# A change to a kernel

A Trainium2 kernel in Tile. Each change is traced through the code before it is run; then its result is given, and at the end why.

## The inputs

From the reference program:

~~~python
D_MODEL = 1024
BATCH = 1
SEQ = 256
DEPTH = 2
N_MEM = 256
D_MIX = D_MODEL
CONV_HEADS = 4
CONV_DIM = D_MIX // 4
CONV_WIDTH = 3
REC_HEADS = 4
REC_DIM = D_MIX // 2
REC_HEAD_DIM = REC_DIM // REC_HEADS
REC_EXPAND = 128
REC_FDIM = REC_HEADS * REC_EXPAND
CHUNK = 64
POOL_DIM = D_MIX - CONV_DIM - REC_DIM
POOL_WINDOWS = (2, 4, 8, 16)
POOL_GROUP = POOL_DIM // len(POOL_WINDOWS)
D_IN = 3 * CONV_DIM + 2 * REC_FDIM + 2 * REC_DIM + POOL_DIM
CA_HEADS = 4
CA_HEAD_DIM = D_MODEL // CA_HEADS
D_FF = 2816
ALPHA = (2.0 * DEPTH) ** 0.25
BETA = (8.0 * DEPTH) ** -0.25
LN_EPS = 1e-5
RMS_EPS = 1e-6
HEAD_DIM = 64
ROPE_THETA = 10000.0
EPS = 1e-6
Q_BLOCK = 128
A_HEADS = 4
MOBA_BLOCK = 256
MOBA_TOPK = 3
B_HEADS = 8
B_KV_HEADS = 2
WINDOW = 128
C_HEADS = 4
C_HALF = HEAD_DIM // 2
N_BRANCH = 3
CONV_W = 3
A_W = A_HEADS * HEAD_DIM
B_QW = B_HEADS * HEAD_DIM
B_KVW = B_KV_HEADS * HEAD_DIM
C_W = C_HEADS * HEAD_DIM
IN_COLS = sum(IN_SIZES)
_drawn_inputs = setup_inputs
def setup_inputs(seed=0):
    out = dict(first_inputs(seed))
    for name, value in second_inputs(seed + 1).items():
        if name != "x":
            out[name + "_2"] = value
    return out
def setup_inputs(seed=0):
    import zlib
    import numpy as np
    out = dict(_drawn_inputs(seed))
    spreads = {}
    factors = {'rec_norm_g': 8.0,
     'pool_scale': 8.0,
     'attn_norm_2': 2.759,
     'qn_a_2': 8.0,
     'kn_a_2': 8.0,
     'qn_b_2': 8.0,
     'kn_b_2': 8.0,
     'sinks_2': 5.985,
     'qn_c_2': 6.21,
     'kn_c_2': 5.924,
     'lam_k1_2': 6.246,
     'subln_2': 4.83,
     'mlp_norm_2': 3.692,
     'conv_b_2': 6.39}
    for name, (base, spread) in spreads.items():
        noise = np.random.default_rng([zlib.crc32(name.encode()), seed]).standard_normal(out[name].shape)
        drawn = base * np.exp(spread * noise) if base else spread * noise
        out[name] = __import__('jax').numpy.asarray(drawn.astype(out[name].dtype))
    for name, factor in factors.items():
        out[name] = (out[name] * factor).astype(out[name].dtype)
    return out
~~~

## The kernel

This version passes the check below. Parts that the changes do not touch are left out, as marked.

~~~python
from contextlib import ExitStack
import numpy as np
import concourse.bass as bass
import concourse.tile as tile
from concourse import mybir
from concourse.masks import make_identity
F32 = mybir.dt.float32
F32R = mybir.dt.float32r
U8 = mybir.dt.uint8
AF = mybir.ActivationFunctionType
OP = mybir.AluOpType
AX = mybir.AxisListType
PSUM = bass.MemoryType.PSUM
D = 1024
DEPTH = 2
DFF = 2816
NC_FF = DFF // 256
ALPHA = (2.0 * DEPTH) ** 0.25
POOL_WINDOWS = (2, 4, 8, 16)
FFN_DEPTH, MLP_DEPTH = 3, 4
LEVELS = (1, 2, 4, 8, 16)
NEG = -1.0e30
LAM_INIT = [0.8 - 0.6 * float(np.exp(-0.3 * i)) for i in range(DEPTH)]
MIX_ORDER = (0, 1, 6, 7, 2, 3, 4, 5)
def _slabs(w, kts=None):
    k, n = w.shape
    kts = list(range(k // 128)) if kts is None else list(kts)
    t = w.reshape(k // 128, 128, n // 512, 512)[kts]
    t = t.reshape(len(kts) // 2, 2, 128, n // 512, 512).transpose(3, 0, 2, 1, 4)
    return t.reshape(-1, 128, 1024)
def _slabs256(w):
    return w.reshape(2, 4, 128, 256).transpose(0, 2, 1, 3).reshape(2, 128, 1024)
def _ffn_order(depth):
    order = [("G", c) for c in range(depth)]
    for c in range(NC_FF):
        order.append(("D", c))
        if c + depth < NC_FF:
            order.append(("G", c + depth))
    return order
def _ffn_slabs(gate, up, down, depth):
    k = gate.shape[0]
    both = np.concatenate([gate.reshape(k, NC_FF, 1, 256), up.reshape(k, NC_FF, 1, 256)], axis=2)
    g = _slabs(both.reshape(k, NC_FF * 512)).reshape(NC_FF, 4, 128, 1024)
    d = down.reshape(NC_FF, 2, 128, 1024)
    return np.concatenate([(g if kind == "G" else d)[c] for kind, c in _ffn_order(depth)], axis=0)
def _qb_perm():
    cols = []
    for j in range(4):
        for h in (j, 4 + j):
            cols.extend(range(64 * h, 64 * h + 64))
    return np.array(cols)
# ... lines 52 to 86 left out
    def cols(v):
        return np.swapaxes(v.reshape(DEPTH, -1, 128), 1, 2)
# ... lines 89 to 101 left out
    def sw(v):
        h = v.shape[1] // 2
        return np.concatenate([v[:, h:], v[:, :h]], axis=1)
# ... lines 105 to 129 left out
    def rope(dim):
        inv = 1.0 / (f(10000.0) ** (np.arange(0, dim, 2, dtype=f) / f(dim)))
        ang = np.arange(256, dtype=f)[:, None] * inv.astype(f)[None, :]
        c, s = np.cos(ang).astype(f), np.sin(ang).astype(f)
        return np.concatenate([c, c], axis=1), np.concatenate([-s, s], axis=1)
# ... lines 135 to 140 left out
class Chain:
    def __init__(self, kern, gen):
        self.k, self.gen, self.ready, self.done = kern, gen, kern.t, False
    def step(self):
        k = self.k
# ... lines 146 to 148 left out
        except StopIteration:
            d, self.done = None, True
        if d is None or self.done:
            self.ready = max(k.mark, k.t)
        elif isinstance(d, At):
            self.ready = max(d, k.t)
        elif isinstance(d, float):
            self.ready = k.t + d
        else:
            self.ready = max(k.t, k.when[d.tensor.name])
        k.mark = outer
class Seg:
    def __init__(self, units, deps=None, post=None):
        self.units, self.deps, self.post = units, deps, post
class Engine:
    def __init__(self, kern, key, eng):
        self.k, self.key, self.eng = kern, key, eng
    def __getattr__(self, name):
        fn = getattr(self.eng, name)
        def call(*args, **kw):
            r = fn(*args, **kw)
            self.k.issued(self.key, name, [a for a in list(args) + list(kw.values()) if hasattr(a, "tensor")],
                          kw.get("accum_out") is not None)
            return r
        return call
class Engines:
    def __init__(self, kern, nc):
        self.tensor = Engine(kern, "pe", nc.tensor)
        self.scalar = Engine(kern, "act", nc.scalar)
        self.vector = Engine(kern, "dve", nc.vector)
        self.gpsimd = Engine(kern, "pool", nc.gpsimd)
        self.sync = Engine(kern, "sp", nc.sync)
class Kernel:
    LAG = 3
    RAW = 4
    SLACK = 0.6
    SLOTS = 42
    LATENCY = {"pe": 0.25, "act": 0.25, "dve": 0.2, "pool": 0.25}
    def __init__(self, ctx, tc, ins, out, nblocks, debug=None):
        self.tc, self.ins, self.out = tc, ins, out
        self.raw_nc = tc.nc
        self.nc = Engines(self, tc.nc)
        self.debug = debug
        self.nblocks = nblocks
        self.small = ctx.enter_context(tc.tile_pool(name="small", bufs=1))
        self.big = ctx.enter_context(tc.tile_pool(name="big", bufs=self.SLOTS))
        self.mid = ctx.enter_context(tc.tile_pool(name="mid", bufs=12))
        self.banks = ctx.enter_context(tc.tile_pool(name="banks", bufs=8, space=PSUM))
        ctx.enter_context(tc.manual_schedule())
        self.mark = 0.0
        self.free = dict.fromkeys(("pe", "act", "dve", "pool", "sp", "dma"), 0.0)
        self.when = {}
        self.read = {}
        self.by = {}
        self.psum = set()
        self.chains = []
        self.raw = {}
        self.blk = {}
        self.uses = {}
        self.nload = 0
        self.nprep = 0
        self.live = 0
        self.ring = 12
        self.nblk = 0
        self.used = 0
        self.half = ([], [])
        self.pos = [0, 0]
        self.ends = []
        self.todo = None
    def b4(self, name, dtype=F32):
        return self.big.tile([128, 1024], dtype, tag="b", name=name)
    def k2(self, name, dtype=F32):
        return self.mid.tile([128, 512], dtype, tag="m", name=name)
    def tiny(self, shape, name, bufs=2, dtype=F32, tag=None):
        return self.small.tile(shape, dtype, tag=tag or name, name=name, bufs=bufs)
    def bank(self, name):
        t = self.banks.tile([128, 512], F32, tag="p", name=name)
        self.psum.add(t.tensor.name)
        return t
    @property
    def t(self):
        return self.free["pe"]
    @t.setter
    def t(self, v):
        self.free["pe"] = v
    def issued(self, key, name, aps, accum):
        names = [a.tensor.name for a in aps]
        start = self.free[key]
        if name == "dma_start":
            start = max(self.free["dma"], self.t, self.when.get(names[1], 0.0))
            size = 4e-6 * float(np.prod(aps[0].shape))
            self.free["dma"] = start + size / 0.33
            end = start + 2.0 + size / 0.33
            self.when[names[0]] = end
            return
        for n in names:
            if self.by.get(n) != key:
                start = max(start, self.when.get(n, 0.0))
        start = max(start, self.read.get(names[0], 0.0))
        size = max(int(np.prod(a.shape[1:])) for a in aps)
        ptr = sum(1 for a in aps[1:] if int(np.prod(a.shape[1:])) == 1) if size > 1 else 0
        if key == "pe":
            n = int(np.prod(aps[2].shape[1:])) if name == "matmul" else 256
            if name == "matmul" and aps[1].dtype == F32:
                n *= 4
            dur = 0.0026 + n / 2400.0
        elif key == "act":
            dur = (size + 80) / 1200.0 + 0.093 * (ptr + accum)
        elif key == "dve":
            fast = name in ("tensor_scalar", "tensor_copy") and names[1] not in self.psum
            cyc = size * (0.5 if fast else 8.0 if name == "reciprocal" else 1.0)
            dur = (cyc + 68 + 62 * ptr) / 960.0
        else:
            dur = 0.3 + 0.165 * size
        end = start + dur
        self.free[key] = end
        for n in names[1:]:
            self.read[n] = max(end, self.read.get(n, 0.0))
        end += self.LATENCY[key]
        self.when[names[0]] = max(end, self.when.get(names[0], 0.0))
        self.by[names[0]] = key
        self.mark = max(self.mark, end)
    def load_more(self, most=None):
        while self.nload < min(self.nblocks, most or self.nprep + self.RAW):
            n = self.nload
            self.raw[n] = self.b4("raw")
            self.nc.sync.dma_start(self.raw[n], self.ins["w_stream"][n])
            self.nload += 1
    def prep_one(self):
# ... lines 278 to 281 left out
        raw = self.raw.pop(n)
        for e in ("act", "dve"):
            self.free[e] = max(self.free[e], self.t - 1.0)
        mark = self.mark
        nc.scalar.activation(hi, raw, AF.Copy)
# ... lines 287 to 292 left out
    def prep_more(self):
        while self.nprep < self.nblocks and self.live < self.ring:
            spare = self.nprep - self.used
            if spare >= 5 and self.free["dve"] > self.t + 0.3:
                break
            self.prep_one()
    def take(self, k):
        b = list(range(self.nblk, self.nblk + k))
        self.nblk += k
        return b
    def spawn(self, gen):
        c = Chain(self, gen)
        self.chains.append(c)
        return c
    def pump(self, slack=0.0):
        again, any_ = True, False
        while again:
            again = False
            for c in list(self.chains):
                while not c.done and c.ready + slack <= self.t:
                    c.step()
                    again = any_ = True
                if c.done and c in self.chains:
                    self.chains.remove(c)
        self.prep_more()
        return any_
    def idle(self, until=None):
        nxt = [c.ready for c in self.chains]
        if until is not None:
            nxt.append(until)
        assert nxt, ("nothing left to wait for", self.pos, self.live, self.ring, self.nprep, self.nblocks)
        self.t = max(self.t + 0.01, min(nxt))
        self.pump()
    def finish(self, c):
        while not c.done:
            self.idle()
    def run(self, hf, seg):
# ... lines 330 to 333 left out
        for i, (b, off, n, xf, out, start, stop) in enumerate(seg.units):
            while b not in self.blk:
                self.prep_one()
            self.used = max(self.used, b + 1)
            hi, lo = self.blk[b]
            xh, xl = xf()
            o = out()
            nc.tensor.matmul(o, xh, hi[:, off:off + n], start=start, stop=False)
            nc.tensor.matmul(o, xl, hi[:, off:off + n], start=False, stop=False)
            nc.tensor.matmul(o, xh, lo[:, off:off + n], start=False, stop=stop)
            if last[b] == i:
                self.uses[b] = self.uses.get(b, 0) + 1
                if self.uses[b] == 2:
                    del self.blk[b]
                    self.live -= 1
            if seg.post and i == len(seg.units) - 1:
                seg.post()
            self.pump(self.SLACK)
    def target(self):
        left = self.ends[self.pos[0]] - self.pos[0]
        return self.LAG if left <= self.LAG else 1
    def phase(self, a, b, free=False):
        assert len(a) == len(b)
        end = len(self.half[0]) + len(a)
        if free:
            end += 99
        self.ends.extend([end] * len(a))
        self.half[0].extend(a)
        self.half[1].extend(b)
    def peek(self, hf):
        while self.pos[hf] >= len(self.half[hf]):
            if self.todo is None or hf == 1:
                return None
            if next(self.todo, None) is None:
                self.todo = None
        return self.half[hf][self.pos[hf]]
    def startable(self, hf, seg):
# ... lines 371 to 376 left out
        if b1 >= self.nprep and self.live + b1 + 1 - self.nprep > self.ring:
            return None
        while b0 >= self.nprep:
            self.prep_one()
        end = max(end, self.when[self.blk[b0][1].tensor.name])
# ... lines 382 to 384 left out
    def main(self, program):
        self.todo = program
        while True:
            self.pump(self.SLACK)
            a, b = self.peek(0), self.peek(1)
            if a is None and b is None:
# ... lines 391 to 413 left out
            def out(cell=cell):
                if "p" not in cell:
                    cell["p"] = self.bank("lin")
                return cell["p"]
# ... lines 418 to 423 left out
    def transposes(self, src, n, k=None):
        tp = self.bank("tp")
        for j in range(n):
            self.nc.tensor.transpose(tp[:, 128 * j:128 * j + 128], src(j), self.ident)
        return tp
    def split(self, xt, j0, ps, n):
        nc = self.nc
        xh = xt[:, 0, j0:j0 + n, :].rearrange("p a b -> p (a b)")
        xl = xt[:, 1, j0:j0 + n, :].rearrange("p a b -> p (a b)")
        nc.scalar.activation(xh, ps, AF.Copy)
        nc.vector.tensor_tensor(xl, ps, xh.bitcast(F32), OP.subtract)
    def split_scaled(self, xt, j0, ps, g, n):
        nc = self.nc
        y = self.k2("ys")[:, 0:128 * n]
        v = lambda a: a.rearrange("p (a b) -> p a b", a=n)
        nc.vector.tensor_tensor(v(y), v(ps), g[:, :, None].to_broadcast([128, n, 128]), OP.mult)
        xh = xt[:, 0, j0:j0 + n, :].rearrange("p a b -> p (a b)")
        xl = xt[:, 1, j0:j0 + n, :].rearrange("p a b -> p (a b)")
        nc.scalar.activation(xh, y, AF.Copy)
        nc.vector.tensor_tensor(xl, y, xh.bitcast(F32), OP.subtract)
    def new_xt(self, name):
        return [self.b4(name, F32R).rearrange("p (s k t) -> p s k t", s=2, k=4) for _ in range(2)]
    @staticmethod
    def xget(xt):
        return lambda k: (xt()[k // 4][:, 0, k % 4, :], xt()[k // 4][:, 1, k % 4, :])
    def rsqrt(self, v, n):
        self.nc.gpsimd.tensor_tensor(v, v, self.neghalf[:, :n], OP.pow)
    def to_xt(self, src, xt, q):
        tp = self.transposes(lambda j: src[:, 512 * q + 128 * j:512 * q + 128 * j + 128], 4)
        self.split(xt[q], 0, tp, 4)
    def setup(self):
        nc, ins, sm = self.nc, self.ins, self.small
# ... lines 456 to 460 left out
        self.ident = sm.tile([128, 128], F32, name="ident")
        make_identity(nc, self.ident)
        self.neghalf = sm.tile([128, 16], F32, name="neghalf")
        nc.vector.memset(self.neghalf, -0.5)
        def const(key, shape, dtype=F32):
            t = sm.tile(shape, dtype, name=key)
            nc.gpsimd.dma_start(t, ins[key])
            return t
# ... lines 469 to 471 left out
        for hf in range(2):
# ... lines 473 to 480 left out
    def consts1(self):
# ... lines 482 to 490 left out
        for l in range(DEPTH):
            c = self.small.tile([128, 12], F32, name=f"cols1{l}")
            self.nc.sync.dma_start(c, ins["cols1"][l])
            self.cols1.append(c)
        rl = self.small.tile([128, DEPTH, 4], F32, name="reclb")
# ... lines 496 to 500 left out
    def lower_bound(self, rl):
        nc = self.nc
        t = self.small.tile([128, 6, 4], F32, name="lbt")
# ... lines 504 to 516 left out
    def load_gb(self, idx):
        g, b = self.b4("lng"), self.b4("lnb")
        src = self.ins["ln_gb"]
        for t, j in ((g, 0), (b, 1)):
            self.nc.sync.dma_start(t, bass.AP(tensor=src.tensor, offset=src.offset + (2 * idx + j) * D,
                                                ap=[[0, 128], [1, D]]))
        return g, b
    def layer_norm(self, hf, banks, scale, gb, cols=None):
# ... lines 525 to 551 left out
    def feed(self, hf, src, m, cols=None):
        nc = self.nc
        xt = self.xt[hf] = self.new_xt("x")
        def out(j):
            tp = self.transposes(lambda i: src[:, 512 * j + 128 * i:512 * j + 128 * i + 128], 4)
            if cols is None:
                self.split(xt[j], 0, tp, 4)
            else:
                self.split_scaled(xt[j], 0, tp, cols[:, 4 * j:4 * j + 4], 4)
        def rest():
            yield m[1]
            out(1)
            if cols is not None:
                rs = self.rs[hf] = self.tiny([128, 1], "rs", 4)
                nc.scalar.activation(self.b4("sqx"), src, AF.Square, accum_out=rs)
                nc.vector.tensor_scalar(rs, rs, 1.0 / D, 1e-6, OP.mult, OP.add)
                self.rsqrt(rs, 1)
# ... lines 569 to 571 left out
    def then(self, hf, gen):
        self.next[hf] = [None, None]
        self.next[hf][0] = self.spawn(gen)
    def hidden(self, hf, ps, hts):
        nc = self.nc
        g = self.k2("hid")
        sg, hid = g[:, 0:256], g[:, 256:512]
        nc.scalar.activation(sg, ps[:, 0:256], AF.Silu)
        nc.vector.tensor_tensor(hid, sg, ps[:, 256:512], OP.mult)
        yield None
        tp = self.transposes(lambda j: hid[:, 128 * j:128 * j + 128], 2)
        ht = self.k2("ht", F32R).rearrange("p (s k t) -> p s k t", s=2, k=2)
        self.split(ht, 0, tp[:, 0:256], 2)
        hts.append(ht)
# ... lines 586 to 592 left out
        for hf in range(2):
# ... lines 594 to 597 left out
            def acc(j, accs=accs):
                if j not in accs:
                    accs[j] = self.bank("down")
                return accs[j]
# ... lines 602 to 605 left out
                    def out(cell=cell):
                        if "p" not in cell:
                            cell["p"] = self.bank("gu")
                        return cell["p"]
# ... lines 610 to 620 left out
                            def post(hf=hf, c=c, cell=cell, hc=hc, hts=hts):
                                hts[c] = []
                                hc[c] = self.spawn(hidden(hf, cell.pop("p"), hts[c], c))
# ... lines 624 to 635 left out
                        def post(hf=hf, accs=accs):
                            finish(hf, [accs.pop(0), accs.pop(1)])
# ... lines 638 to 641 left out
    def ready(self, hf):
        return self.next[hf][:1]
    def ready2(self, hf):
        return self.next[hf]
    def on_x(self, hf):
        return [lambda: self.ready(hf), lambda: self.ready2(hf)]
    def ffn(self, idx, cols=None):
        gb = self.load_gb(idx)
        def finish(hf, banks):
            self.then(hf, self.layer_norm(hf, banks, 2.0, gb, cols))
        yield from self.ffn_phase(lambda hf, ps, hts, c: self.hidden(hf, ps, hts), finish, FFN_DEPTH)
# ... lines 653 to 688 left out
        def done_out(hf):
            def f(c, ps):
                banks[hf].append(ps)
                if c == 1:
                    self.then(hf, self.layer_norm(hf, banks[hf], 1.0, gb))
            return f
        def deps(hf):
            return [lambda: [chains.get(("c", hf))], lambda: [chains.get(("r", hf))]]
# ... lines 697 to 699 left out
    def load_pool(self, l):
        self.wpool = self.tiny([64, 4, 128], "wpool", 1, tag="sh2")
        self.nc.gpsimd.dma_start(self.wpool, self.ins["pool_w"][l])
    def new_mix(self, hf):
        if self.mix[hf] is None:
            self.mix[hf] = self.new_xt("mix")
        return self.mix[hf]
    def scores(self, hf, l, zfq):
        nc = self.nc
        def v4(t, o):
            return t[:, o:o + 512].rearrange("p (h t) -> p h t", h=4)
# ... lines 711 to 724 left out
        S = v4(sa, 0)
        nc.vector.memset(sa[:, :512], 0.0)
        q, k = v4(qk, 0), v4(qk, 512)
        def product(out, m=None):
            for j in range(4):
                nc.tensor.matmul(out[:, 128 * j:128 * j + 128], k[:, j, :], q[:, j, :], start=True, stop=True)
        def keep(ps, lev):
            mk = self.levels[:, 128 * lev:128 * lev + 128][:, None, :].to_broadcast([128, 4, 128])
            nc.vector.copy_predicated(S, mk, ps.rearrange("p (h t) -> p h t", h=4))
# ... lines 734 to 737 left out
        at = At(self.mark)
# ... lines 739 to 778 left out
    def recur(self, hf, l, chains, vg):
        nc = self.nc
        yield from self.wait(chains, [("s", hf)])
        yield vg[hf]
        r = self.rec[hf]
        S = r["S"]
# ... lines 785 to 790 left out
        on = self.b4("on")
# ... lines 792 to 863 left out
        def mem_in(mh):
            mt[mh] = self.new_xt("memt")
            yield tok[mh]
            for q in range(2):
                self.to_xt(tok[mh], mt[mh], q)
        mc = [self.spawn(mem_in(mh)) for mh in range(2)]
        def k_chain(mh, c, kt):
            yield kt
            tp = self.transposes(lambda j: kt[:, 128 * j:128 * j + 128], 4)
            if self.kT[c] is None:
                self.kT[c] = self.b4("kT").rearrange("p (a s) -> p a s", a=4)
            nc.scalar.activation(self.kT[c][:, :, 128 * mh:128 * mh + 128],
                                 tp.rearrange("p (a s) -> p a s", a=4), AF.Copy)
        def done_k(mh):
            def f(c, ps):
                kt = self.b4("ktok")
                nc.scalar.activation(kt[:, :512], ps, AF.Copy)
                kch[mh, c] = self.spawn(k_chain(mh, c, kt))
            return f
        def done_v(mh, c):
            def f(_, ps):
                if c == 0:
                    self.v[mh] = self.b4("v")
                nc.scalar.activation(self.v[mh][:, 512 * c:512 * c + 512], ps, AF.Copy)
                self.vch.add((mh, c))
            return f
# ... lines 890 to 894 left out
        def more_v(c):
            bl = self.take(4)
            self.phase(*[self.linear(self.xget(lambda mh=mh: mt[mh]), 1, bl, done_v(mh, c)) for mh in range(2)])
# ... lines 898 to 900 left out
    def cross(self, l):
# ... lines 902 to 905 left out
        def attend(hf, c, qt):
# ... lines 907 to 920 left out
            nc.vector.tensor_reduce(mx[:, 0:2], ps.rearrange("p (e s) -> p e s", e=2), axis=AX.X, op=OP.max)
            nc.vector.tensor_scalar(mx[:, 2:4], mx[:, 0:2], -1.0 / 16, None, OP.mult)
            p = self.b4("cap")
            for e in range(2):
                s = slice(256 * e, 256 * e + 256)
                nc.scalar.activation(p[:, s], ps[:, s], AF.Exp, bias=mx[:, 2 + e:3 + e], scale=1.0 / 16,
                                     accum_out=mx[:, 4 + e:5 + e])
            nc.vector.reciprocal(mx[:, 4:6], mx[:, 4:6])
            for e in range(2):
                s = slice(256 * e, 256 * e + 256)
                nc.vector.tensor_scalar(p[:, s], p[:, s], mx[:, 4 + e:5 + e], None, OP.mult)
            yield None
            tp = self.transposes(lambda j: p[:, 128 * j:128 * j + 128], 4)
            pT = p[:, 512:]
            nc.scalar.activation(pT, tp, AF.Copy)
            yield None
            while not {(0, c), (1, c)} <= self.vch:
                yield 0.3
            ps = self.bank("po")
# ... lines 940 to 950 left out
        def done_q(hf):
            def f(c, ps):
                qt = self.b4("qt")
                nc.scalar.activation(qt[:, :512], ps, AF.Copy)
                ch[hf, c] = self.spawn(attend(hf, c, qt))
            return f
        bl = self.take(8)
        self.phase(*[self.linear(self.xget(lambda hf=hf: self.xt[hf]), 2, bl, done_q(hf),
                                 self.on_x(hf)) for hf in range(2)])
        yield True
        self.more_v(1)
        yield True
        gb = self.load_gb(4 * l + 2)
        bl = self.take(8)
        banks = [[], []]
        def done_o(hf):
            def f(c, ps):
                banks[hf].append(ps)
                if c == 1:
                    self.then(hf, self.layer_norm(hf, banks[hf], 1.0, gb))
            return f
        self.phase(*[self.linear(self.xget(lambda hf=hf: self.ot[hf]), 2, bl, done_o(hf),
                                 [lambda hf=hf, c=c: [ch.get((hf, c))] for c in range(2)]) for hf in range(2)])
        yield True
    def consts2(self):
        nc, ins = self.nc, self.ins
        self.amask = self.const("amask", [128, 256])
        self.rope = []
        for hf in range(2):
            t = self.tiny([128, 192], f"rope{hf}", 2, tag="sh4")
            nc.gpsimd.dma_start(t, ins["rope"][hf])
            self.rope.append(t)
        self.cols2 = []
        for l in range(DEPTH):
            t = self.small.tile([128, 17], F32, name=f"cols2{l}")
            nc.gpsimd.dma_start(t, ins["cols2"][l])
            self.cols2.append(t)
    def consts2_layer(self, l):
        nc, ins = self.nc, self.ins
        self.conv2 = self.tiny([128, NC_FF * 16], "conv2", bufs=2)
        nc.gpsimd.dma_start(self.conv2, ins["conv2"][l])
        rows = self.tiny([128, 776], "rows2", 1, tag="sh1")
        src = ins["rows2"]
        nc.gpsimd.dma_start(rows, bass.AP(tensor=src.tensor, offset=src.offset + l * 776, ap=[[0, 128], [1, 776]]))
        self.rows2 = rows
        self.tab = {}
        tabs = {k: self.tiny([128, 2, 2, 2, w], f"tab{k}", 1, tag=tag)
                for k, w, tag in (("a", 64, "sh2"), ("b", 64, "sh3"), ("c", 32, "sh5"))}
        for hf in range(2):
# ... lines 1000 to 1007 left out
        o = 640
        self.sinks = rows[:, o:o + 8]
        lt = self.tiny([128, 2, 32], "lamt", bufs=1)
        lq = rows[:, o + 8:o + 72].rearrange("p (a d) -> p a d", a=2)
        lk = rows[:, o + 72:o + 136].rearrange("p (a d) -> p a d", a=2)
        nc.vector.tensor_tensor(lt, lq, lk, OP.mult)
        ls = self.tiny([128, 3], "lams", bufs=1)
        nc.vector.tensor_reduce(ls[:, 0:2], lt, axis=AX.X, op=OP.add)
        nc.scalar.activation(ls[:, 0:2], ls[:, 0:2], AF.Exp)
        nc.vector.tensor_tensor(ls[:, 2:3], ls[:, 1:2], ls[:, 0:1], OP.subtract)
        nc.vector.tensor_scalar(ls[:, 2:3], ls[:, 2:3], LAM_INIT[l], None, OP.subtract)
        self.neglam = ls[:, 2:3]
        sg = self.tiny([128, 1], "sublng", bufs=1)
        nc.vector.tensor_scalar(sg, self.cols2[l][:, 16:17], 1.0 - LAM_INIT[l], None, OP.mult)
        self.subg = sg
    def residual(self, hf, banks, cols, scale=None):
# ... lines 1024 to 1035 left out
        if cols is None:
            nc.sync.dma_start(self.out[128 * hf:128 * hf + 128, :], x)
            return
        yield from self.feed(hf, x, m, cols)
    def head_norm_rope(self, hf, ps, nh, w, tabs, out):
        nc = self.nc
        n = nh * w
        tmp = self.b4("rt")
        sq, t = tmp[:, :n], tmp[:, 512:512 + n]
        ss = self.tiny([128, 16], "hss")
        nc.scalar.activation(sq, ps, AF.Square, scale=self.rs[hf])
        nc.vector.tensor_reduce(ss[:, :nh], sq.rearrange("p (h d) -> p h d", h=nh), axis=AX.X, op=OP.add)
        nc.vector.tensor_scalar(ss[:, :nh], ss[:, :nh], 1.0 / w, 1e-6, OP.mult, OP.add)
        self.rsqrt(ss[:, :nh], nh)
        yield None
        nc.vector.tensor_scalar(ss[:, :nh], ss[:, :nh], self.rs[hf], None, OP.mult)
        v = lambda a: a.rearrange("p (h d) -> p h d", h=nh)
        nc.vector.tensor_tensor(v(t), v(ps), ss[:, :nh, None].to_broadcast([128, nh, w]), OP.mult)
        hw = w // 2
        for (h0, h1, tb) in tabs:
            m = h1 - h0
            tt, sw, oo = v(t)[:, h0:h1], v(sq)[:, h0:h1], v(out)[:, h0:h1]
            cb = tb[:, 0, :][:, None, :].to_broadcast([128, m, w])
            sb = tb[:, 1, :][:, None, :].to_broadcast([128, m, w])
            nc.vector.tensor_tensor(oo, tt, cb, OP.mult)
            nc.vector.tensor_tensor(sw[:, :, :hw], tt[:, :, hw:], sb[:, :, :hw], OP.mult)
            nc.vector.tensor_tensor(sw[:, :, hw:], tt[:, :, :hw], sb[:, :, hw:], OP.mult)
            nc.vector.tensor_tensor(oo, oo, sw, OP.add)
    def mixer2(self, l):
        nc = self.nc
        self.qk2 = [{}, {}]
        self.v2 = [None, None]
        self.hrs = [None, None]
        self.gate = [[None] * 3 for _ in range(2)]
        self.yt = [None, None]
        ch = {}
        def tab(kind, hf, qk):
            return self.tab[kind, hf][:, :, qk, :]
        def qk_chain(hf, ps, nh, w, tabs, key, kb=False):
            o = self.b4("qkr")
            n = nh * w
            yield from self.head_norm_rope(hf, ps, nh, w, tabs, o[:, :n])
            yield None
            tp = self.transposes(lambda j: o[:, 128 * j:128 * j + 128], n // 128)
            tl, o0 = {"a": (0, 0), "qb": (0, 512), "c": (1, 0), "kb": (1, 512)}[key]
            if tl not in self.qk2[hf]:
                self.qk2[hf][tl] = self.b4("qkT")
            dst = self.qk2[hf][tl][:, o0:o0 + n]
            nc.scalar.activation(dst, tp[:, :n], AF.Copy)
            self.qk2[hf][key] = dst
        def done(hf):
            def f(c, ps):
                if c == 5:
                    self.hrs[hf] = self.tiny([128, 1], "hrs", 4)
                    nc.vector.tensor_scalar(self.hrs[hf], self.rs[hf], 0.5, None, OP.mult)
                if c == 0:
                    ch["qa", hf] = self.spawn(qk_chain(hf, ps, 8, 64, [(0, 4, tab("a", hf, 0)), (4, 8, tab("a", hf, 1))], "a"))
                elif c == 1:
                    self.v2[hf] = self.b4("v2")
                    nc.scalar.activation(self.v2[hf][:, 0:256], ps[:, 0:256], AF.Copy, scale=self.rs[hf])
                    nc.scalar.activation(self.v2[hf][:, 256:384], ps[:, 384:512], AF.Copy, scale=self.rs[hf])
# ... lines 1097 to 1116 left out
        for hf in range(2):
# ... lines 1118 to 1121 left out
            def out(cell=cell):
                if "p" not in cell:
                    cell["p"] = self.bank("lin")
                return cell["p"][:, 0:256]
# ... lines 1126 to 1130 left out
        self.phase(*both)
        yield True
        wb = self.take(8)
        self.mg = [None, None]
        mch = {}
        self.mt2 = [None, None]
        def merge_chain(hf):
            yield self.mg[hf]
            self.mt2[hf] = self.new_xt("mt2")
            for q in range(2):
                self.to_xt(self.mg[hf], self.mt2[hf], q)
        both = []
        for hf in range(2):
            segs = []
            yf = self.xget(lambda hf=hf: self.yt[hf])
            for n in range(2):
                cell = {}
                def out(br, cell=cell):
                    if br not in cell:
                        cell[br] = self.bank("br")
                    return cell[br]
# ... lines 1152 to 1166 left out
                def deps(br, hf=hf):
                    return [ch.get((b, hf)) for b in br]
                def mk(k, br, k0, k1, n=n, yf=yf, out=out):
                    return (wb[4 * n + k // 2], 512 * (k % 2), 512, lambda k=k: yf(k),
                            lambda br=br: out(br), k == k0, k == k1)
# ... lines 1172 to 1175 left out
        self.phase(*both)
        yield True
        bl = self.take(8)
        banks = [[], []]
        def done_out(hf):
            def f(c, ps):
                banks[hf].append(ps)
                if c == 1:
                    self.then(hf, self.residual(hf, banks[hf], self.cols2[l][:, 8:16], 0.5))
            return f
        self.phase(*[self.linear(self.xget(lambda hf=hf: self.mt2[hf]), 2, bl, done_out(hf),
                                 [lambda hf=hf: [mch.get(hf)]] * 2) for hf in range(2)])
        yield True
    def new_yt(self, hf):
        if self.yt[hf] is None:
            self.yt[hf] = self.new_xt("yt")
        return self.yt[hf]
    def wait(self, ch, keys):
        while not all(k in ch and ch[k].done and ch[k].ready <= self.t for k in keys):
            yield 0.3
    def group_scores(self, hf, heads, q, k, window):
        nc = self.nc
        nk = 128 * (hf + 1)
        ps = self.bank("as")
        for i, (r0, nr, qc, kc) in enumerate(heads):
            for kh in range(hf + 1):
                nc.tensor.matmul(ps[:, nk * i + 128 * kh:nk * i + 128 * kh + 128],
                                 q[r0:r0 + nr, qc:qc + 128], k[kh][r0:r0 + nr, kc:kc + 128],
                                 start=True, stop=True)
        n = len(heads)
        p3 = ps[:, :n * nk].rearrange("p (h s) -> p h s", h=n)
        own = p3[:, :, 128 * hf:128 * hf + 128]
        nc.vector.tensor_tensor(own, own, self.amask[:, 0:128][:, None, :].to_broadcast([128, n, 128]), OP.add)
        if window and hf:
            pv = p3[:, :, 0:128]
            nc.vector.tensor_tensor(pv, pv, self.amask[:, 128:256][:, None, :].to_broadcast([128, n, 128]), OP.add)
        return p3
    def pv(self, hf, p3, n, w, vcol):
        nc = self.nc
        nk = hf + 1
        tiles = [(i, kh) for i in range(n) for kh in range(nk)]
        pT = self.b4("pT")
        for g in range(0, len(tiles), 4):
            grp = tiles[g:g + 4]
            tp = self.transposes(lambda j: p3[:, grp[j][0], 128 * grp[j][1]:128 * grp[j][1] + 128], len(grp))
            nc.scalar.activation(pT[:, 128 * g:128 * (g + len(grp))], tp[:, :128 * len(grp)], AF.Copy)
        yield None
        ps = self.bank("pvo")
        for x, (i, kh) in enumerate(tiles):
            nc.tensor.matmul(ps[:, w * i:w * i + w], pT[:, 128 * x:128 * x + 128],
                             self.v2[kh][:, vcol(i):vcol(i) + w], start=(kh == 0), stop=(kh == nk - 1))
        self.po = ps
    def y_out(self, hf, on, kt0, n, g=None):
        yield None
        tp = self.transposes(lambda j: on[:, 128 * j:128 * j + 128], n)
        yt = self.new_yt(hf)
        if g is None:
            self.split(yt[kt0 // 4], kt0 % 4, tp[:, 0:128 * n], n)
        else:
            self.split_scaled(yt[kt0 // 4], kt0 % 4, tp[:, 0:128 * n], g, n)
    def softmax_group(self, p3, n, nk, scale, sink=None, norm=True):
        nc = self.nc
        p = self.b4("pe")
        pv = p[:, :n * nk].rearrange("p (h s) -> p h s", h=n)
        mx = self.tiny([128, 24], "amx", bufs=4)
        m, nm, sm, sk = mx[:, 0:n], mx[:, 4:4 + n], mx[:, 8:8 + n], mx[:, 12:12 + n]
        nc.vector.tensor_reduce(m, p3, axis=AX.X, op=OP.max)
        if sink is None:
            nc.vector.tensor_scalar(nm, m, -scale, None, OP.mult)
        else:
            nc.vector.scalar_tensor_tensor(m, m, scale, sink, OP.mult, OP.max)
            nc.vector.tensor_scalar(nm, m, -1.0, None, OP.mult)
            nc.vector.tensor_tensor(sk, sink, m, OP.subtract)
            nc.scalar.activation(sk, sk, AF.Exp)
        for i in range(n):
            nc.scalar.activation(pv[:, i, :], p3[:, i, :], AF.Exp, bias=nm[:, i:i + 1], scale=scale,
                                 accum_out=sm[:, i:i + 1])
        if sink is not None:
            nc.vector.tensor_tensor(sm, sm, sk, OP.add)
        nc.vector.reciprocal(sm, sm)
        return pv, sm
    def head_out(self, on, po, slots, sm):
        n, st = len(slots), slots[1] - slots[0] if len(slots) > 1 else 1
        o = on.rearrange("p (h d) -> p h d", d=64)[:, slots[0]:slots[-1] + 1:st]
        self.nc.vector.tensor_tensor(o, po[:, :64 * n].rearrange("p (h d) -> p h d", h=n),
                                     sm[:, :, None].to_broadcast([128, n, 64]), OP.mult)
    def attn_a(self, hf, ch):
        yield from self.wait(ch, [("qa", 0), ("qa", hf)])
        nk = 128 * (hf + 1)
        q = self.qk2[hf][0]
        ks = [self.qk2[j][0] for j in range(hf + 1)]
        on = self.k2("aon")[:, 0:256]
        for b in range(2):
            p3 = self.group_scores(hf, [(64 * b, 64, 128 * t, 256 + 128 * t) for t in range(2)], q, ks, False)
            pv, sm = self.softmax_group(p3, 2, nk, 0.125)
            yield None
            yield from self.pv(hf, pv, 2, 64, lambda i: 64 * (2 * i + b))
            self.head_out(on, self.po, [b, 2 + b], sm)
        yield from self.y_out(hf, on, 4, 2)
    def attn_b(self, hf, ch):
        yield from self.wait(ch, [("kb", 0), ("kb", hf), ("qb", hf)])
        nk = 128 * (hf + 1)
        q = self.qk2[hf][0][:, 512:]
        ks = [self.qk2[j][1][:, 512:640] for j in range(hf + 1)]
        on = self.k2("bon")
        n = 4 if hf == 0 else 2
        for t0 in range(0, 4, n):
            for b in range(2):
                p3 = self.group_scores(hf, [(64 * b, 64, 128 * t, 0) for t in range(t0, t0 + n)], q, ks, True)
                pv, sm = self.softmax_group(p3, n, nk, 0.125, self.sinks[:, 4 * b + t0:4 * b + t0 + n])
                yield None
                yield from self.pv(hf, pv, n, 64, lambda i: 256 + 64 * b)
                self.head_out(on, self.po, [2 * t + b for t in range(t0, t0 + n)], sm)
        yield from self.y_out(hf, on, 0, 4)
    def attn_c(self, hf, ch):
        nc = self.nc
        yield from self.wait(ch, [("qc", 0), ("qc", hf)])
        nk = 128 * (hf + 1)
        q = self.qk2[hf][1]
        ks = [self.qk2[j][1] for j in range(hf + 1)]
        on = self.k2("con")[:, 0:256]
        for h in range(4):
            p3 = self.group_scores(hf, [(32 * h, 32, 128 * t, 256 + 128 * t) for t in range(2)], q, ks, False)
            pv, sm = self.softmax_group(p3, 2, nk, 32 ** -0.5)
            nc.vector.tensor_scalar(sm[:, 1:2], sm[:, 1:2], self.neglam, None, OP.mult)
            nc.vector.tensor_scalar(pv[:, 0, :], pv[:, 0, :], sm[:, 0:1], None, OP.mult)
            nc.vector.scalar_tensor_tensor(pv[:, 0, :], pv[:, 1, :], sm[:, 1:2], pv[:, 0, :], OP.mult, OP.add)
            yield None
            yield from self.pv(hf, pv, 1, 64, lambda i: 384 + 64 * h)
            nc.scalar.activation(on[:, 64 * h:64 * h + 64], self.po[:, :64], AF.Copy)
        v = on.rearrange("p (h d) -> p h d", h=4)
        sq = self.k2("csq")[:, 0:256].rearrange("p (h d) -> p h d", h=4)
        ss = self.tiny([128, 4], "css")
        nc.vector.tensor_tensor(sq, v, v, OP.mult)
        nc.vector.tensor_reduce(ss, sq, axis=AX.X, op=OP.add)
        nc.vector.tensor_scalar(ss, ss, 1.0 / 64, 1e-6, OP.mult, OP.add)
        self.rsqrt(ss, 4)
        nc.vector.tensor_tensor(v, v, ss[:, :, None].to_broadcast([128, 4, 64]), OP.mult)
        yield from self.y_out(hf, on, 6, 2, self.subg)
    def mlp(self, l, last):
        nc = self.nc
        edge = {}
        cv = self.conv2.rearrange("p (c j k) -> p c j k", c=NC_FF, j=4)
        def hidden(hf, ps, hts, c):
            u = self.b4("u")
            nc.scalar.activation(u[:, :512], ps, AF.Copy, scale=self.rs[hf])
            yield u
            while hf == 1 and c not in edge:
                yield 0.3
            tp = self.transposes(lambda j: u[:, 128 * j:128 * j + 128], 4)
# ... lines 1326 to 1334 left out
            if hf == 0:
                e = self.tiny([128, 4, 2], "edge", bufs=6)
                nc.vector.tensor_copy(e, t4[:, :, 126:128])
                edge[c] = e
            else:
                e = edge.pop(c)
                x = self.tiny([128, 4, 3], "edgx", bufs=2)
                nc.vector.tensor_tensor(x[:, :, 0:2], e, w[:, :, 0:1].to_broadcast([128, 4, 2]), OP.mult)
                nc.vector.tensor_tensor(x[:, :, 2], e[:, :, 1], w[:, :, 1], OP.mult)
# ... lines 1344 to 1346 left out
            s = self.k2("ms")[:, 0:256].rearrange("p (j t) -> p j t", j=2)
            nc.scalar.activation(s, y[:, 0:2, :], AF.Silu)
            nc.vector.tensor_tensor(s, s, y[:, 2:4, :], OP.mult)
            yield None
# ... lines 1351 to 1354 left out
        def finish(hf, banks):
            self.then(hf, self.residual(hf, banks, None if last else self.cols2[l + 1][:, 0:8]))
        yield from self.ffn_phase(hidden, finish, MLP_DEPTH)
    def build(self):
        self.setup()
        self.spawn(self.consts1())
        self.main(self.program())
        for hf in range(2):
            self.finish(self.next[hf][0])
    def program(self):
        for l in range(DEPTH):
            self.ring = 12
            yield from self.ffn(4 * l)
            self.ring = 11
            yield from self.mixer(l)
            yield from self.cross(l)
            self.ring = 12
            if l < DEPTH - 1:
                yield from self.ffn(4 * l + 3)
        self.consts2()
        self.consts2_layer(0)
        yield from self.ffn(4 * DEPTH - 1, self.cols2[0][:, 0:8])
        for l in range(DEPTH):
            self.ring = 9
            yield from self.mixer2(l)
            self.ring = 12
            yield from self.mlp(l, l == DEPTH - 1)
            if l + 1 < DEPTH:
                self.consts2_layer(l + 1)
def _body(tc, ins, out, nblocks, debug=None):
    with ExitStack() as ctx:
        Kernel(ctx, tc, ins, out, nblocks, debug).build()
def kernel(**inputs):
    import concourse.bacc as _bacc
    from concourse.bass_utils import run_bass_kernel_spmd as _run
    arrays = _pack({k: np.asarray(v) for k, v in inputs.items()})
    nc = _bacc.Bacc("TRN2", target_bir_lowering=False, num_devices=1)
    ins = {k: nc.dram_tensor(f"in_{k}_dram", a.shape, mybir.dt.from_np(a.dtype), kind="ExternalInput").ap()
           for k, a in arrays.items()}
    out = nc.dram_tensor("out_0_dram", (256, D), F32, kind="ExternalOutput").ap()
    with tile.TileContext(nc) as tc:
        _body(tc, ins, out, arrays["w_stream"].shape[0])
    r = _run(nc, [{f"in_{k}_dram": a for k, a in arrays.items()}], core_ids=[0])
    return r.results[0]["out_0_dram"].reshape(1, 256, D)
~~~

## The check

Each version is built for the chip and then run in the instruction-level simulator with its race detector on. The run must end, and the outputs must be finite and agree with the reference within bounds. A version can fail by a data race, a semaphore race, a deadlock, NaN or inf, wrong values, a read of memory that it has not written, or a refusal by the build. The simulator fills memory that was never written with NaN and refuses most reads of bytes that still belong to an earlier tile. Tile gives a tile its slot at its first write; tiles of one tag take their slots in the order in which the code first writes them, while other ready work may be reordered; a deadlock over slots is found when the kernel is built.

## Change 1, to the kernel above

~~~diff
--- before.py
+++ after.py
@@ -167,6 +167,8 @@
         fn = getattr(self.eng, name)
         def call(*args, **kw):
             r = fn(*args, **kw)
+            if name == "activation":
+                self.k.tables(args[2])
             self.k.issued(self.key, name, [a for a in list(args) + list(kw.values()) if hasattr(a, "tensor")],
                           kw.get("accum_out") is not None)
             return r
@@ -181,7 +183,8 @@
 class Kernel:
     LAG = 3
     RAW = 4
-    SLACK = 0.6
+    SLACK = 0.3
+    HOLDS = 5
     SLOTS = 42
     LATENCY = {"pe": 0.25, "act": 0.25, "dve": 0.2, "pool": 0.25}
     def __init__(self, ctx, tc, ins, out, nblocks, debug=None):
@@ -215,6 +218,8 @@
         self.pos = [0, 0]
         self.ends = []
         self.todo = None
+        self.holds = 0
+        self.table = 0
     def b4(self, name, dtype=F32):
         return self.big.tile([128, 1024], dtype, tag="b", name=name)
     def k2(self, name, dtype=F32):
@@ -231,6 +236,11 @@
     @t.setter
     def t(self, v):
         self.free["pe"] = v
+    def tables(self, func):
+        table = {AF.Exp: 0, AF.Tanh: 0, AF.Sigmoid: 1, AF.Silu: 2}.get(func, self.table)
+        if table != self.table:
+            self.free["act"] += 1.28
+            self.table = table
     def issued(self, key, name, aps, accum):
         names = [a.tensor.name for a in aps]
         start = self.free[key]
@@ -1074,7 +1084,9 @@
         def qk_chain(hf, ps, nh, w, tabs, key, kb=False):
             o = self.b4("qkr")
             n = nh * w
+            self.holds += 1
             yield from self.head_norm_rope(hf, ps, nh, w, tabs, o[:, :n])
+            self.holds -= 1
             yield None
             tp = self.transposes(lambda j: o[:, 128 * j:128 * j + 128], n // 128)
             tl, o0 = {"a": (0, 0), "qb": (0, 512), "c": (1, 0), "kb": (1, 512)}[key]
@@ -1196,6 +1208,9 @@
     def group_scores(self, hf, heads, q, k, window):
         nc = self.nc
         nk = 128 * (hf + 1)
+        while self.holds >= self.HOLDS:
+            yield 0.3
+        self.holds += 1
         ps = self.bank("as")
         for i, (r0, nr, qc, kc) in enumerate(heads):
             for kh in range(hf + 1):
@@ -1237,7 +1252,7 @@
         nc = self.nc
         p = self.b4("pe")
         pv = p[:, :n * nk].rearrange("p (h s) -> p h s", h=n)
-        mx = self.tiny([128, 24], "amx", bufs=4)
+        mx = self.tiny([128, 24], "amx", bufs=8)
         m, nm, sm, sk = mx[:, 0:n], mx[:, 4:4 + n], mx[:, 8:8 + n], mx[:, 12:12 + n]
         nc.vector.tensor_reduce(m, p3, axis=AX.X, op=OP.max)
         if sink is None:
@@ -1247,9 +1262,12 @@
             nc.vector.tensor_scalar(nm, m, -1.0, None, OP.mult)
             nc.vector.tensor_tensor(sk, sink, m, OP.subtract)
             nc.scalar.activation(sk, sk, AF.Exp)
+        yield None
         for i in range(n):
             nc.scalar.activation(pv[:, i, :], p3[:, i, :], AF.Exp, bias=nm[:, i:i + 1], scale=scale,
                                  accum_out=sm[:, i:i + 1])
+        self.holds -= 1
+        yield None
         if sink is not None:
             nc.vector.tensor_tensor(sm, sm, sk, OP.add)
         nc.vector.reciprocal(sm, sm)
@@ -1266,8 +1284,8 @@
         ks = [self.qk2[j][0] for j in range(hf + 1)]
         on = self.k2("aon")[:, 0:256]
         for b in range(2):
-            p3 = self.group_scores(hf, [(64 * b, 64, 128 * t, 256 + 128 * t) for t in range(2)], q, ks, False)
-            pv, sm = self.softmax_group(p3, 2, nk, 0.125)
+            p3 = yield from self.group_scores(hf, [(64 * b, 64, 128 * t, 256 + 128 * t) for t in range(2)], q, ks, False)
+            pv, sm = yield from self.softmax_group(p3, 2, nk, 0.125)
             yield None
             yield from self.pv(hf, pv, 2, 64, lambda i: 64 * (2 * i + b))
             self.head_out(on, self.po, [b, 2 + b], sm)
@@ -1281,8 +1299,8 @@
         n = 4 if hf == 0 else 2
         for t0 in range(0, 4, n):
             for b in range(2):
-                p3 = self.group_scores(hf, [(64 * b, 64, 128 * t, 0) for t in range(t0, t0 + n)], q, ks, True)
-                pv, sm = self.softmax_group(p3, n, nk, 0.125, self.sinks[:, 4 * b + t0:4 * b + t0 + n])
+                p3 = yield from self.group_scores(hf, [(64 * b, 64, 128 * t, 0) for t in range(t0, t0 + n)], q, ks, True)
+                pv, sm = yield from self.softmax_group(p3, n, nk, 0.125, self.sinks[:, 4 * b + t0:4 * b + t0 + n])
                 yield None
                 yield from self.pv(hf, pv, n, 64, lambda i: 256 + 64 * b)
                 self.head_out(on, self.po, [2 * t + b for t in range(t0, t0 + n)], sm)
@@ -1295,8 +1313,8 @@
         ks = [self.qk2[j][1] for j in range(hf + 1)]
         on = self.k2("con")[:, 0:256]
         for h in range(4):
-            p3 = self.group_scores(hf, [(32 * h, 32, 128 * t, 256 + 128 * t) for t in range(2)], q, ks, False)
-            pv, sm = self.softmax_group(p3, 2, nk, 32 ** -0.5)
+            p3 = yield from self.group_scores(hf, [(32 * h, 32, 128 * t, 256 + 128 * t) for t in range(2)], q, ks, False)
+            pv, sm = yield from self.softmax_group(p3, 2, nk, 32 ** -0.5)
             nc.vector.tensor_scalar(sm[:, 1:2], sm[:, 1:2], self.neglam, None, OP.mult)
             nc.vector.tensor_scalar(pv[:, 0, :], pv[:, 0, :], sm[:, 0:1], None, OP.mult)
             nc.vector.scalar_tensor_tensor(pv[:, 0, :], pv[:, 1, :], sm[:, 1:2], pv[:, 0, :], OP.mult, OP.add)
~~~

### Trace

1. The diff, hunk by hunk.
- `Engine.call`: calls `self.k.tables(args[2])` after each activation; Python cost model only.
- `SLACK` 0.6 to 0.3, new `HOLDS = 5`: trace order of chains and segments.
- `self.holds`, `self.table`: Python counters.
- `tables`: adds 1.28 to `free["act"]`; trace order only.
- `qk_chain`: `holds` raised around `head_norm_rope`; PSUM tag "p".
- `group_scores`: now a generator that waits for `holds < 5` and raises it before `bank("as")`.
- `amx`: bufs 4 to 8, tile [128, 24] fp32.
- `softmax_group`: two new yields, and `holds -= 1` after the Exp loop; tags "p", "b" ("pe"), "amx".
- `attn_a`, `attn_b`, `attn_c`: both calls become `yield from`.

2. Can `args[2]` fail? Every printed activation passes the function third and positionally, as in `activation(hi, raw, AF.Copy)` and `activation(sk, sk, AF.Exp)`. `.get(func, self.table)` covers Copy and Square. AF.Tanh and AF.Sigmoid are enum members. Activations in layer_norm, scores, recur, mlp and mixer2 are left out. No instruction, operand or dtype is added.

3. Are the generators consumed? `group_scores` and `softmax_group` each have three printed callers and the diff converts all six calls. `return p3` and `return pv, sm` become the values of `yield from`. `attend` uses its own `mx` and `p`, so it is untouched. `Chain.step` handles `yield 0.3` by `k.t + d` and `yield None` by `max(k.mark, k.t)`.

4. Does `holds` balance? In `attn_c`, h = 0: +1 in `group_scores`, -1 after the Exp loop; the same for h = 1, 2, 3, net 0. `attn_b` makes 2 trips for hf = 0 (n = 4) and 4 for hf = 1 (n = 2), `attn_a` makes 2; each trip is one +1 and one -1. `qk_chain` is +1 then -1 around a generator with one `yield None`. The test and the increment have no yield between them, so two chains cannot both pass at holds = 4.

5. Can the wait spin for ever? A holder in `softmax_group` has only `yield None` before its decrement; a holder in `head_norm_rope` likewise. Neither waits on another chain, so each resumes once `self.t` passes its mark, and `idle` advances `t` by at least 0.01. `qk_chain` never waits, so `holds` can exceed 5, which only delays attention chains. The trace terminates on these lines.

6. Do the new yields expose shared Python state? `self.po = ps` is the last line of `pv`, and `head_out(on, self.po, ...)` or the Copy in `attn_c` follows with no yield; the diff adds none there. `p3`, `pv`, `sm`, `b`, `h` are locals of each generator. `self.sinks` and `self.neglam` are read in the chain of the layer that set them. `consts2_layer(l + 1)` comes after `mlp(l)`, and the out-projection depends on the attention chains through `deps`, whose use is partly left out.

7. PSUM tag "p", 8 slots. An "as" bank used to be written and fully read within one step. Its last read, `activation(pv[:, i, :], p3[:, i, :], AF.Exp, ...)`, now comes one yield later, so other chains trace in between. Under `manual_schedule`, a deadlock can arise if a ninth tile is first written while eight others still have readers traced later. Banks held across yields:
- "as" banks and the `ps` of a `qk_chain` inside `head_norm_rope`: counted by `holds`; attention adds only up to 5.
- accumulators of the running segments: one "lin" per half in the in-projection, held across `self.pump`, so 2.
- "tp" and "pvo": written and read in one step (`transposes` then Copy; matmuls then `head_out`), so 1 at a time.
The sum is 5 + 2 + 1 = 8, exactly the pool.

8. What does that sum miss? Three things. First, a `qk_chain` raises `holds` without waiting; its `ps` is a former "lin" bank, uncounted between `spawn` and the first step. `Chain.__init__` sets `ready = kern.t`, but `pump(self.SLACK)` tests `c.ready + slack <= self.t`, so a new unit can start first. Second, can 5 attention holds coincide with qk chains? `attn_*` for hf waits on its q and k chains, so hf = 0 attention (at most 3 chains) overlaps hf = 1 qk chains, and six attention chains at once imply that all qk chains are done. Third, the "br" phase opens up to three banks per cell, `cell[br] = self.bank("br")`. Its segments depend on `ch.get((b, hf))`, so a "br" bank of half hf opens only after that branch's chain has finished, which lowers the possible holds. Each finished chain trades one possible "as" for one possible "br", so "as" plus "br" stays near 6, plus a transient. Which branches gate which segment, and when cells are evacuated, is in lines left out, as are `main` and `startable`; no overflow follows from the printed lines.

9. Tag "amx". `mx` is first written by `tensor_reduce(m, ...)` and last read in `head_out` (or the `sm` scalings of `attn_c`), now across more yields. Each chain holds one at a time: the previous one is finished in the trace before the next `softmax_group`. At most 6 chains run, 6 ≤ 8. Growth is four slots of 96 bytes, 384 bytes per partition. Big is 42 × 4 KiB = 168 KiB, mid 12 × 2 KiB = 24 KiB, 192 KiB together; the small pool is partly left out, so the total cannot be formed.

10. Tag "b", 42 slots. `p = self.b4("pe")` is created before the first yield, but its first write is the Exp loop after it, so it takes its slot then. It lived across a yield into `pv` before as well, so each chain still holds one "pe" and one "pT". More chains may overlap, against `ring = 9` blocks, 4 raw tiles and the activations; the left-out lines prevent a full count. This is a second possible slot deadlock, not a shown one.

11. Reads before writes. `nm` is written before the first yield and read as bias after. `sm` is written by `accum_out` for i = 0..n-1, then read after the second yield by the sink add and `reciprocal`. `sk` is written and exponentiated before the first yield. All lie in the chain's own `mx`, and Tile derives the semaphores from these accesses; no wait is removed. The masked adds on `own` and the Exp reads touch one PSUM tile from two engines, and Tile serializes same-bank pairs within a tensor.

12. Weighing. No certain fault was found. The arithmetic is unchanged and only trace order moves. The possible faults, in order: a slot deadlock on "p" at build time (steps 7 and 8), one on "b" under the changed `SLACK` and table costs, then lack of SBUF space from `amx`. The riskiest new access is the Exp read of `p3` after the new yield, bounded by `while self.holds >= self.HOLDS: yield 0.3`. The forecast is a pass, with deadlock the likeliest failure.

Verdict before the run: it passes the check (chance of passing: 72 in 100).

### Result

The version passed the check.

## Why change 1 passed

A near version deadlocked:

~~~text
DeadlockException: Deadlock detected!
Tile amx_10800 (needed by I-10801, InstTensorReduce from kernel.py::169) is waiting for a slot of tag 'amx' (without tag= or offset=, a tile's tag is its name) of pool 'small' (bufs=4); all of that tag's slots are held by amx_10511, amx_10553, amx_10647, amx_10683.
If the tiles on a line above must be live at the same time, raise bufs= for their tag or give some of them another tag.
  line 1405, in kernel: with tile.TileContext(nc) as tc:
~~~

From that version to this one:

~~~diff
--- before.py
+++ after.py
@@ -168,4 +168,6 @@
         def call(*args, **kw):
             r = fn(*args, **kw)
+            if name == "activation":
+                self.k.tables(args[2])
             self.k.issued(self.key, name, [a for a in list(args) + list(kw.values()) if hasattr(a, "tensor")],
                           kw.get("accum_out") is not None)
@@ -182,5 +184,5 @@
     LAG = 3
     RAW = 4
-    SLACK = 0.6
+    SLACK = 0.3
     HOLDS = 5
     SLOTS = 42
@@ -218,4 +220,5 @@
         self.todo = None
         self.holds = 0
+        self.table = 0
     def b4(self, name, dtype=F32):
         return self.big.tile([128, 1024], dtype, tag="b", name=name)
@@ -234,4 +237,9 @@
     def t(self, v):
         self.free["pe"] = v
+    def tables(self, func):
+        table = {AF.Exp: 0, AF.Tanh: 0, AF.Sigmoid: 1, AF.Silu: 2}.get(func, self.table)
+        if table != self.table:
+            self.free["act"] += 1.28
+            self.table = table
     def issued(self, key, name, aps, accum):
         names = [a.tensor.name for a in aps]
@@ -1245,5 +1253,5 @@
         p = self.b4("pe")
         pv = p[:, :n * nk].rearrange("p (h s) -> p h s", h=n)
-        mx = self.tiny([128, 24], "amx", bufs=4)
+        mx = self.tiny([128, 24], "amx", bufs=8)
         m, nm, sm, sk = mx[:, 0:n], mx[:, 4:4 + n], mx[:, 8:8 + n], mx[:, 12:12 + n]
         nc.vector.tensor_reduce(m, p3, axis=AX.X, op=OP.max)
~~~

The weakest place was the slot ring of tag `amx`. `mx` takes its slot at `tensor_reduce(m, p3, ...)` and keeps it until the last read of `sm`. The two yields added to `softmax_group` stretch that span from 2 to 4 yields in `attn_a` and `attn_b`, whose last read is in `head_out`. In `attn_c` the span goes from 0 to 2 yields, because its `sm` scalings used to follow in the same step. That difference protected `bufs=4` in the earlier kernel: only four chains held `mx` across yields, and the issue order likely never put a fifth tile beside them.

Now three attention chains per half can each hold one `mx`, 6 in all. `HOLDS` does not bound them, because `self.holds -= 1` comes before the last read of `sm`, and 5 already exceeds 4.

The rule comes from the message: tiles of one tag that must be live together need that many slots. In the near version `amx_10800`, first written by the `InstTensorReduce` I-10801, waited while `amx_10511`, `amx_10553`, `amx_10647` and `amx_10683` held all four slots. Their last readers were likely issued later; the message does not name the chains. `bufs=8` covers 6. Each chain issues its last read before its next `softmax_group`, so it never holds two. Behaviour on the chip: not run.

The trace in hindsight. Step 9 decided it: one `mx` per chain, 3 × 2 = 6 chains, 8 slots. Step 12 ranked the PSUM tag first and listed `amx` only as a space risk, whereas the near version deadlocked on `amx` slots. Step 9 counted `attn_c` among the 6 but did not say that its hold of `mx` across yields is new. The pass settles, for this issue order, the doubts on tag "p" (steps 7 and 8, 5 + 2 + 1 = 8), on tag "b" (step 10) and on SBUF space. Steps 2, 6, 8 and 10 and the chain count of step 9 rested partly on left-out lines.

To carry over. When yields are added inside a helper of interleaved generator chains in a manually scheduled Tile kernel, list every tile first written before a new yield and last read after it, small statistics tiles included. Compare the number of chains that can hold one at once with the `bufs` of its tag.
